# A change to a kernel

A Trainium2 kernel in Tile. Each change is traced through the code before it is run; then its result is given, and at the end why.

## The inputs

From the reference program:

~~~python
D_MODEL = 2048
BATCH = 1
SEQ = 512
DEPTH = 1
HEAD_DIM = 128
N_MIX_HEADS = D_MODEL // HEAD_DIM
A_HEADS = N_MIX_HEADS // 4
B_HEADS = (N_MIX_HEADS - A_HEADS) // 2
C_HEADS = N_MIX_HEADS - A_HEADS - B_HEADS
A_DK = HEAD_DIM
A_DV = HEAD_DIM
A_W = A_HEADS * A_DK
B_W = B_HEADS * HEAD_DIM
C_W = C_HEADS * HEAD_DIM
MIX_W = A_W + B_W + C_W
IN_SPLITS = [A_W, A_W, A_W, A_W, B_W, B_W, B_W, B_HEADS, C_W, C_W, C_W]
IN_COLS = sum(IN_SPLITS)
A_CHUNK = 64
B_Q_BLOCK = 128
C_BLOCK = 256
C_TOPK = 3
C_Q_BLOCK = 64
D_FF = 5632
CONV_W = 3
PLE_DIM = 256
EPS = 1e-6
TINY = 1e-30
NEG = -1e30
kernel_name = "hymba_style_hgrn2_fox_moba_hybrid"
_drawn_inputs = setup_inputs
def setup_inputs(seed: int = 0) -> dict:
    key = jax.random.key(seed)
    ks = jax.random.split(key, 21)
    f32 = jnp.float32
    def nrm(k, shape, scale):
        return jax.random.normal(k, shape, f32) * scale
    return {
        "x": nrm(ks[0], (BATCH, SEQ, D_MODEL), 1.0),
        "p": nrm(ks[1], (DEPTH, BATCH, SEQ, PLE_DIM), 1.0),
        "attn_norm": 1.0 + nrm(ks[2], (DEPTH, D_MODEL), 0.02),
        "w_in": nrm(ks[3], (DEPTH, D_MODEL, IN_COLS), D_MODEL ** -0.5),
        "fox_bf": nrm(ks[4], (DEPTH, B_HEADS), 0.1),
        "lb_logits": nrm(ks[5], (DEPTH, A_W), 0.1),
        "hgrn_onorm": 1.0 + nrm(ks[6], (DEPTH, A_DV), 0.02),
        "fox_qnorm": 1.0 + nrm(ks[7], (DEPTH, HEAD_DIM), 0.02),
        "fox_knorm": 1.0 + nrm(ks[8], (DEPTH, HEAD_DIM), 0.02),
        "moba_qnorm": 1.0 + nrm(ks[9], (DEPTH, HEAD_DIM), 0.02),
        "moba_knorm": 1.0 + nrm(ks[10], (DEPTH, HEAD_DIM), 0.02),
        "w_out": nrm(ks[11], (DEPTH, MIX_W, D_MODEL), MIX_W ** -0.5),
        "ffn_norm": 1.0 + nrm(ks[12], (DEPTH, D_MODEL), 0.02),
        "w_gate": nrm(ks[13], (DEPTH, D_MODEL, D_FF), D_MODEL ** -0.5),
        "w_up": nrm(ks[14], (DEPTH, D_MODEL, D_FF), D_MODEL ** -0.5),
        "conv_w": nrm(ks[15], (DEPTH, CONV_W, D_FF), CONV_W ** -0.5),
        "conv_b": nrm(ks[16], (DEPTH, D_FF), 0.01),
        "w_down": nrm(ks[17], (DEPTH, D_FF, D_MODEL), D_FF ** -0.5),
        "ple_norm": 1.0 + nrm(ks[18], (DEPTH, D_MODEL), 0.02),
        "w_ple_gate": nrm(ks[19], (DEPTH, D_MODEL, D_MODEL), D_MODEL ** -0.5),
        "w_ple_proj": nrm(ks[20], (DEPTH, PLE_DIM, D_MODEL), PLE_DIM ** -0.5),
    }
def setup_inputs(seed=0):
    import zlib
    import numpy as np
    out = dict(_drawn_inputs(seed))
    spreads = {}
    factors = {'attn_norm': 4.015,
     'fox_bf': 4.382,
     'hgrn_onorm': 8.0,
     'fox_qnorm': 8.0,
     'fox_knorm': 8.0,
     'moba_qnorm': 8.0,
     'moba_knorm': 8.0,
     'ffn_norm': 11.855,
     'conv_b': 32.2,
     'ple_norm': 200.0,
     'p': 8.0,
     'w_ple_gate': 8.0,
     'w_ple_proj': 8.0}
    for name, (base, spread) in spreads.items():
        noise = np.random.default_rng([zlib.crc32(name.encode()), seed]).standard_normal(out[name].shape)
        drawn = base * np.exp(spread * noise) if base else spread * noise
        out[name] = __import__('jax').numpy.asarray(drawn.astype(out[name].dtype))
    for name, factor in factors.items():
        out[name] = (out[name] * factor).astype(out[name].dtype)
    return out
~~~

## The kernel

This version passes the check below. Parts that the changes do not touch are left out, as marked.

~~~python
import math
from contextlib import ExitStack
import concourse.bass as bass
import concourse.tile as tile
from concourse import mybir
from concourse._compat import with_exitstack
from concourse.masks import make_identity
F32 = mybir.dt.float32
F32R = mybir.dt.float32r
I32 = mybir.dt.int32
AF = mybir.ActivationFunctionType
ALU = mybir.AluOpType
AX = mybir.AxisListType
P = 128
T = 512
NT = T // P
D = 2048
KT = D // P
NB = 512
A_H, B_H, C_H = 4, 6, 6
D_FF = 5632
NJ = D_FF // NB
PLE = 256
EPS = 1e-6
TINY = 1e-30
NEG = -1e30
QSCALE = 128 ** -0.5
AQ, AFC, AI, AG = 0, 512, 1024, 1536
BQ, BK, BV, BF_ = 2048, 2816, 3584, 4352
# ... lines 30 to 42 stand in the diff
    ctx: ExitStack,
    tc: tile.TileContext,
    x, p, attn_norm, w_in, fox_bf, lb_logits, hgrn_onorm, fox_qnorm, fox_knorm,
    moba_qnorm, moba_knorm, w_out, ffn_norm, w_gate, w_up, conv_w, conv_b, w_down,
    ple_norm, w_ple_gate, w_ple_proj, out,
):
    nc = tc.nc
    PE, ACT, DVE, POOL, SP = nc.tensor, nc.scalar, nc.vector, nc.gpsimd, nc.sync
    x, p, out = x[0], p[0, 0], out[0]
# ... lines 52 to 65 stand in the diff
        return f"{s}_{uid[0]}"
    def page(s="pg", dt=F32):
        return pages.tile([P, NB], dt, tag="pg", name=name(s))
    def small(s="sm"):
        return spool.tile([P, 16], F32, tag="sm", name=name(s))
    def const(shape, s, dt=F32):
        return cpool.tile(shape, dt, tag=s, name=s)
    def mbank():
        return mpsum.tile([P, NB], F32, tag="m", name=name("m"))
    ident = const([P, P], "ident")
    make_identity(nc, ident)
    ones = const([P, P], "ones")
    POOL.memset(ones, 1.0)
    neghalf = const([P, 16], "neghalf")
    POOL.memset(neghalf, -0.5)
    warm = const([P, 1], "warm")
    def rsqrt(y, a, n):
        t = small("nt")
        POOL.tensor_tensor(y[:, :n], a[:, :n], neghalf[:, :n], op=ALU.pow)
        POOL.tensor_tensor(t[:, :n], y[:, :n], y[:, :n], op=ALU.mult)
        POOL.tensor_tensor(t[:, :n], t[:, :n], a[:, :n], op=ALU.mult)
        POOL.tensor_scalar(t[:, :n], t[:, :n], -0.5, 1.5, op0=ALU.mult, op1=ALU.add)
        POOL.tensor_tensor(y[:, :n], y[:, :n], t[:, :n], op=ALU.mult)
    groups = []
    bg = []
    later = []
    def tick():
        for g in list(bg):
            try:
                next(g)
            except StopIteration:
                bg.remove(g)
    def after(gen):
        def g():
            yield
            yield from gen
        bg.append(g())
    def drain(*gens):
        for g in gens:
            while g in bg:
                try:
                    next(g)
# ... lines 108 to 197 stand in the diff
            tick()
    def rows_to_columns(parts, t):
        n = sum(r for _, r in parts)
        raw = page("rows")
        POOL.memset(raw[:, :P], 0.0)
        o = 0
        for ap, r in parts:
            SP.dma_start(raw[o : o + r, :P], ap)
            o += r
        for _ in range(10):
            yield
        ps = mbank()
        PE.transpose(ps[:, :P], raw[:, :P], ident)
        yield
        DVE.tensor_copy(t, ps[:, :n])
        yield
    def rows(ap, r):
        return ap.rearrange("o (r c) -> (o r) c", c=P) if r > 1 else ap
    xp = [[None] * 4 for _ in range(4)]
    xk = [None] * 4
    def load_xk(kt):
        xk[kt] = page("x").rearrange("p (t c) -> p t c", t=4)
        SP.dma_start(xk[kt], x[:, kt * P : kt * P + P].rearrange("(t p) c -> p t c", p=P))
    def load_x(c):
        for t in range(NT):
            xp[t][c] = page("x")
            SP.dma_start(xp[t][c], x[t * P : t * P + P, c * NB : c * NB + NB])
    g_attn = const([P, KT], "g_attn")
    gains = const([P, 41], "gains")
    def load_g_attn():
        load_xk(0)
        raw = page("ga")
# ... lines 230 to 232 left out
        ps = mbank()
# ... lines 234 to 247 left out
    g_ffn, g_ple, lbl = gains[:, 0:KT], gains[:, KT : 2 * KT], gains[:, 32:36]
    g_on, g_fq, g_fk, g_mq, g_mk = (gains[:, 36 + i : 37 + i] for i in range(5))
    state = {}
    class Act:
        def __init__(self, gain):
            self.gain = gain
            self.h, self.l = [None] * KT, [None] * KT
            self.ss = const([P, 4, 7], name("ss"))
            POOL.memset(self.ss, 0.0)
            self.rstd = const([P, 4], name("rstd"))
            self.rb = None
            self.done = 0
            self.stats = 0
        def get(self, kt):
            return self.h[kt], self.l[kt]
        def turn(self, kt, src):
            c, o = kt // 4, (kt % 4) * P
            ps = mbank()
            for t in range(NT):
                s = src[t][c][:, o : o + P] if c or src is not xp else xk[kt][:, t, :]
                PE.transpose(ps[:, t * P : t * P + P], s, ident)
            self.h[kt], self.l[kt] = page("ah", F32R), page("al", F32R)
            gk = self.gain[:, kt : kt + 1]
            ACT.activation(self.h[kt], ps, AF.Copy, scale=gk)
            DVE.scalar_tensor_tensor(
                self.l[kt], ps, gk, self.h[kt].bitcast(F32), op0=ALU.mult, op1=ALU.subtract
            )
            self.done += 1
        def stat(self, t, c, src):
            junk = page("junk")
            ACT.activation(junk, src[t][c], AF.Square, accum_out=self.ss[:, t, 3 + c : 4 + c])
        def finish(self):
            a = small("a")
            DVE.tensor_reduce(a[:, :4], self.ss, axis=AX.X, op=ALU.add)
            POOL.tensor_scalar(a[:, :4], a[:, :4], 1.0 / D, EPS, op0=ALU.mult, op1=ALU.add)
            rsqrt(self.rstd, a, 4)
            self.stats = 1
        def broadcast(self):
            dg = page("dg")
            for t in range(NT):
                DVE.tensor_scalar(dg[:, t * P : t * P + P], ident, self.rstd[:, t : t + 1], None, op0=ALU.mult)
            yield
            yield
# ... lines 291 to 297 stand in the diff
            for t in range(NT):
                self.stat(t, c, src)
                yield
        def turn_gen(self, src, c):
            yield
            for k in range(4):
                self.turn(4 * c + k, src)
                yield
        def finish_gen(self, rb):
            self.finish()
            yield
            if rb:
                yield from self.broadcast()
                yield
    aT, cT, eT = Act(g_attn), Act(g_ffn), Act(g_ple)
    def need_turned(act):
        def need(kts):
            while act.done <= kts[-1]:
                assert bg
                tick()
        return need
    lb, oml = const([P, A_H], "lb"), const([P, A_H], "oml")
    def lower_bounds():
# ... lines 321 to 323 left out
        DVE.tensor_tensor(e[:, :n], lbl, m[:, :n], op=ALU.subtract)
# ... lines 325 to 333 left out
    def level_masks():
        for h in (1, 2, 4, 8, 16, 32, 64):
            nb = 64 // h
# ... lines 337 to 347 left out
            key = len(lvl) % 2
            if key == 0:
                state["mi"] = pages.tile([P, NB], I32, tag="pg", name=name("mi"))
# ... lines 351 to 359 left out
        DVE.tensor_tensor(a_q[b], ps, aT.rb, op=ALU.mult)
# ... lines 361 to 363 left out
        DVE.tensor_tensor(z, ps, aT.rb, op=ALU.mult)
        ACT.activation(f, z, AF.Sigmoid)
        ACT.activation(k, z, AF.Sigmoid, scale=-1.0)
        DVE.tensor_scalar(f, f, oml[:, b : b + 1], lb[:, b : b + 1], op0=ALU.mult, op1=ALU.add)
        DVE.tensor_scalar(f, f, TINY, None, op0=ALU.max)
# ... lines 369 to 376 left out
    def hgrn(heads):
        for h in heads:
# ... lines 379 to 450 left out
            sq, st, rs = page("asq"), small("ast"), small("ars")
# ... lines 452 to 472 left out
    units = [
        dict(heads=[("C", 0), ("C", 1), ("B", 4), ("B", 5)]),
        dict(heads=[("B", 0), ("B", 1), ("B", 2), ("B", 3)]),
        dict(heads=[("C", 2), ("C", 3), ("C", 4), ("C", 5)]),
# ... lines 477 to 479 left out
        for kind, i in heads:
# ... lines 481 to 497 left out
        ACT.activation(a, a, AF.Exp, scale=-1.0)
        ACT.activation(a, a, AF.Ln, bias=1.0)
        DVE.tensor_scalar(m, z, 0.0, None, op0=ALU.min)
# ... lines 501 to 513 left out
        ps = mbank()
# ... lines 515 to 522 left out
        ps = mbank()
# ... lines 524 to 531 left out
        POOL.iota(di, pattern=[[1, NB]], base=-(NB - P), channel_multiplier=-1)
# ... lines 533 to 538 left out
    def evac_qk(u, key):
        def evac(b, ps):
            t = page("nat")
            ACT.copy(t, ps)
            u.setdefault(key, [None] * 4)[b] = t
            if b == 3:
                g = prep(u, key)
                u["prep" + key] = g
                bg.append(g)
        return evac
    def evac_v(u, lo, n, gates=False, last=True):
        def evac(b, ps):
            v = u.setdefault("v", [None] * 4)
            if v[b] is None:
                v[b] = (page("vh", F32R), page("vl", F32R))
            r = aT.rstd[:, b : b + 1]
            vh, vl = (t[:, lo : lo + n] for t in v[b])
            ACT.activation(vh, ps[:, :n], AF.Copy, scale=r)
            DVE.scalar_tensor_tensor(vl, ps[:, :n], r, vh.bitcast(F32), op0=ALU.mult, op1=ALU.subtract)
            if gates:
                DVE.scalar_tensor_tensor(
                    fox["z"][:, b, :], ps[:, n : n + B_H], aT.rstd[:, b : b + 1], fox["bf"],
                    op0=ALU.mult, op1=ALU.add,
                )
            if b == 3:
                if gates:
                    bg.append(fox_gates())
                if last:
                    u["vdone"] = True
        return evac
    def prep(u, key):
        nat = u[key]
        heads = u["heads"]
        st, c = small("qst"), small("qc")
# ... lines 573 to 579 left out
        rb = aT.rstd.unsqueeze(2).to_broadcast([P, 4, 4])
# ... lines 581 to 585 left out
        POOL.tensor_tensor(cv, cv, rb, op=ALU.mult)
# ... lines 587 to 596 left out
        for h in range(4):
# ... lines 598 to 602 left out
            kind = heads[h][0]
# ... lines 604 to 620 left out
    def attention(u):
        heads = u["heads"]
        tiles = [(h, i) for h in range(4) for i in range(NT)]
        S, Pt, Tp, pts, hv, pvs = {}, {}, {}, {}, {}, {}
        sums, parts = {}, {}
        def setup(h):
            kind, idx = heads[h]
# ... lines 628 to 637 left out
        def split(h):
            parts[h] = []
            for t in (u["qT"][h], u["kT"][h]):
                th, tl = page("th", F32R), page("tl", F32R)
                ACT.copy(th, t)
                DVE.tensor_tensor(tl, t, th.bitcast(F32), op=ALU.subtract)
                parts[h] += [th, tl]
        def gate(h):
            kind, idx = heads[h]
# ... lines 647 to 655 left out
        def bias(n):
            h, i = tiles[n]
            kind, idx = heads[h]
# ... lines 659 to 666 left out
            else:
                sl = 2.0 ** (-8.0 * (idx + 1) / C_H)
# ... lines 669 to 710 left out
        def turned(n):
# ... lines 712 to 715 left out
            src = Tp.pop(n)[:, : (i + 1) * P].rearrange("p (j t) -> p j t", t=P)
            ACT.copy(ph, src)
            DVE.tensor_tensor(pl, src, ph.bitcast(F32), op=ALU.subtract)
        def pv(h):
# ... lines 720 to 723 left out
            for j in range(NT):
                o = pvs[h][:, j * P :]
                vh, vl = (t[:, h * P : h * P + P] for t in u["v"][j])
# ... lines 727 to 729 left out
        def finish(h):
            kind, idx = heads[h]
            kt = (A_H if kind == "B" else A_H + B_H) + idx
# ... lines 733 to 743 left out
        for n in range(len(tiles) + 3):
# ... lines 745 to 760 left out
            if n < len(tiles):
# ... lines 762 to 764 left out
                if i == 3 and h < 3:
                    split(h + 1)
            if n >= 5 and (n - 5) % 4 == 0:
                yield from pv((n - 5) // 4)
            yield
    def split_mix(kts):
        for kt in kts:
            mixh[kt], mixl[kt] = page("mh", F32R), page("ml", F32R)
            ACT.copy(mixh[kt], mix[kt])
            DVE.tensor_tensor(mixl[kt], mix[kt], mixh[kt].bitcast(F32), op=ALU.subtract)
            mix[kt] = None
            yield
    hp = [[None] * 4 for _ in range(4)]
    def load_h(c):
        for t in range(NT):
            hp[t][c] = page("h")
            SP.dma_start(hp[t][c], x[t * P : t * P + P, c * NB : c * NB + NB])
            yield
    def evac_o1(c):
        def evac(b, ps):
            DVE.tensor_tensor(hp[b][c], ps, hp[b][c], op=ALU.add)
        return evac
    def evac_o2(c):
# ... lines 788 to 796 stand in the diff
            yield from act.finish_gen(rb)
    conv = {}
    gg = {}
    hid = {}
    def conv_constants():
        r = lambda ap: ap.rearrange("o (r c) -> (o r) c", c=P)
        n = D_FF // P
        conv["w01"], conv["w2b"] = const([P, 2 * n], "cw01"), const([P, 2 * n], "cw2b")
        yield from rows_to_columns([(r(conv_w[0][0:1]), n), (r(conv_w[0][1:2]), n)], conv["w01"])
        yield
        yield from rows_to_columns([(r(conv_w[0][2:3]), n), (r(conv_b), n)], conv["w2b"])
        yield
    def conv_col(k, ct):
        n = D_FF // P
# ... lines 811 to 855 stand in the diff
        pt = [page("p") for _ in range(2)]
        for t in range(NT):
            SP.dma_start(pt[t // 2][:, (t % 2) * PLE : (t % 2) * PLE + PLE], p[t * P : t * P + P, :])
        yield
        yield
        for k in range(2):
            ps = mbank()
            for t in range(NT):
                o = (t % 2) * PLE + k * P
                PE.transpose(ps[:, t * P : t * P + P], pt[t // 2][:, o : o + P], ident)
            ph[k], pl[k] = page("ph", F32R), page("pl", F32R)
# ... lines 867 to 877 stand in the diff
            m = NB // 2 if (b, c) == (3, 3) else NB
            for o in range(0, NB, m):
                s, sg = slice(o, o + m), page("sg")
                ACT.activation(sg[:, s], ps[:, s], AF.Sigmoid, scale=eT.rstd[:, b : b + 1])
                DVE.tensor_tensor(sg[:, s], sg[:, s], q[:, s], op=ALU.mult)
                DVE.tensor_tensor(sg[:, s], sg[:, s], hp[b][c][:, s], op=ALU.add)
                SP.dma_start(out[b * P : b * P + P, c * NB + o : c * NB + o + m], sg[:, s])
        return evac
    allk = list(range(KT))
    krow = lambda kt: kt * P
    need_a = need_turned(aT)
    def once(fn):
        done = []
        def need(kts):
            if not done:
                done.append(1)
                fn()
        return need
    first = [[0], [1], [2], [3], [4, 5], [6, 7], [8, 9, 10, 11], [12, 13, 14, 15]]
    groups.append(Group(2, w_in, krow, [(AI, NB)], aT.get, allk, evac_ai, need=need_a, kgs=first))
    groups.append(Group(1, w_in, krow, [(AQ, NB)], aT.get, allk, evac_aq))
    groups.append(Group(1, w_in, krow, [(AFC, NB)], aT.get, allk, evac_af))
    def evac_ag_last(b, ps):
        evac_ag(b, ps)
        if b == 3:
            state["ag"] = 1
    groups.append(Group(2, w_in, krow, [(AG, NB)], aT.get, allk, evac_ag_last))
    for n, u in enumerate(units):
        heads = u["heads"]
        need = None
        if n == 0:
            need = once(lambda: bg.extend([fox_constants(), moba_constants()]))
        if n == 2:
            vneed = once(lambda: (drain(*state["A"]), bg.append(split_mix([0, 1, 2, 3]))))
        groups.append(Group(2, w_in, krow, columns(heads, BQ, CQ), aT.get, allk, evac_qk(u, "q"), need=need))
        groups.append(Group(2, w_in, krow, columns(heads, BK, CK), aT.get, allk, evac_qk(u, "k")))
        if n == 0:
            groups.append(
                Group(2, w_in, krow, [(BV + 4 * P, 2 * P + B_H)], aT.get, allk, evac_v(u, 256, 256, True, False), kpg=8, kpc=4)
            )
            groups.append(Group(2, w_in, krow, [(CV, 2 * P)], aT.get, allk, evac_v(u, 0, 256), kpg=8, kpc=4))
        else:
            groups.append(
                Group(2, w_in, krow, columns(heads, BV, CV), aT.get, allk, evac_v(u, 0, NB), need=vneed if n == 2 else None)
            )
    units[1]["split"] = units[2]["split"] = True
    mk = lambda kt: (mixh[kt], mixl[kt])
    order1 = [0, 1, 2, 3, 8, 9, 10, 11, 4, 5, 6, 7]
    for c in range(4):
        def need(kts, c=c):
            if c == 0 and kts[0] == 0:
                drain(units[0]["attn"])
                bg.append(split_mix([8, 9, 10, 11]))
                bg.append(load_h(0))
            if c == 0 and kts[0] == 4:
                drain(units[1]["attn"])
            while c == 0 and mixh[kts[-1]] is None:
                tick()
            if c < 3 and kts[0] == 8:
# ... lines 937 to 967 stand in the diff
        load_xk(1)
        advance_dma(2)
        load_xk(2)
        advance_dma(3)
        load_xk(3)
        advance_split(1)
        aT.turn(0, xp)
        def stat_k(kt):
            sq = page("sq")
            ACT.activation(sq, xk[kt].rearrange("p t c -> p (t c)"), AF.Square)
            DVE.tensor_reduce(aT.ss[:, :, kt], sq.rearrange("p (t c) -> p t c", t=4), axis=AX.X, op=ALU.add)
        plan = {}
        def at(n, fn, *args):
            plan.setdefault(n, []).append((fn, args))
        for i in (1, 2, 3):
            at(4 * i - 3, aT.turn, i, xp)
            at(4 * i - 3, load_x, i)
        for i in range(4):
            at(12 + 2 * i, aT.turn, 4 + i, xp)
            at(13 + 2 * i, stat_k, i)
        for i in range(8):
            at(20 + i, aT.turn, 8 + i, xp)
        for i, n in enumerate((20, 21, 22, 23, 24, 24, 25, 25, 26, 26, 27, 27)):
            at(n, aT.stat, i % 4, 1 + i // 4, xp)
# ... lines 992 to 1005 left out
def kernel(**inputs):
# ... lines 1007 to 1013 left out
    for name in _INS:
        a = _np.ascontiguousarray(inputs[name])
        arrays[f"in_{name}_dram"] = a
        args.append(nc.dram_tensor(f"in_{name}_dram", a.shape, _mybir.dt.from_np(a.dtype), kind="ExternalInput").ap())
    for i, (shape, dtype) in enumerate(_OUTS):
        dt = _mybir.dt.from_np(_np.dtype(dtype))
        args.append(nc.dram_tensor(f"out_{i}_dram", shape, dt, kind="ExternalOutput").ap())
# ... lines 1021 to 1025 left out
~~~

## The check

Each version is built for the chip and then run in the instruction-level simulator with its race detector on. The run must end, and the outputs must be finite and agree with the reference within bounds. A version can fail by a data race, a semaphore race, a deadlock, NaN or inf, wrong values, a read of memory that it has not written, or a refusal by the build. The simulator fills memory that was never written with NaN and refuses most reads of bytes that still belong to an earlier tile. Tile gives a tile its slot at its first write; tiles of one tag take their slots in the order in which the code first writes them, while other ready work may be reordered; a deadlock over slots is found when the kernel is built.

## Change 1, to the kernel above

~~~diff
--- before.py
+++ after.py
@@ -30,13 +30,14 @@
 CQ, CK, CV = 4358, 5126, 5894
 CHUNK = 1056
 class Group:
-    def __init__(self, form, w, rows, cols, act, kts, evac, need=None, kpg=4, kpc=2, kgs=None):
+    def __init__(self, form, w, rows, cols, act, kts, evac, need=None, kpg=4, kpc=2, kgs=None, banks="gggg"):
         self.form, self.w, self.rows, self.cols, self.act = form, w, rows, cols, act
         self.n = sum(n for _, n in cols)
         self.evac = evac
         self.need = need
         self.kgs = kgs or [kts[i : i + kpg] for i in range(0, len(kts), kpg)]
         self.kpc = kpc
+        self.banks = banks
         self.ps = None
 @with_exitstack
 def hybrid_layer_kernel(
@@ -52,14 +53,21 @@
     w_in, w_out, w_gate, w_up = w_in[0], w_out[0], w_gate[0], w_up[0]
     w_down, w_ple_gate, w_ple_proj = w_down[0], w_ple_gate[0], w_ple_proj[0]
     wpool = ctx.enter_context(tc.tile_pool(name="wpool", bufs=4))
-    pages = ctx.enter_context(tc.tile_pool(name="pages", bufs=67))
+    pages = ctx.enter_context(tc.tile_pool(name="pages", bufs=69))
     cpool = ctx.enter_context(tc.tile_pool(name="cpool", bufs=1))
     spool = ctx.enter_context(tc.tile_pool(name="spool", bufs=40))
-    bpool = ctx.enter_context(tc.tile_pool(name="bpool", bufs=1))
     dpool = ctx.enter_context(tc.tile_pool(name="dpool", bufs=1, space=bass.MemoryType.DRAM))
     gpsum = ctx.enter_context(tc.tile_pool(name="gpsum", bufs=4, space=bass.MemoryType.PSUM))
     mpsum = ctx.enter_context(tc.tile_pool(name="mpsum", bufs=4, space=bass.MemoryType.PSUM))
+    bctx = ExitStack()
+    bpool = bctx.enter_context(tc.tile_pool(name="bpool", bufs=1))
     ctx.enter_context(tc.manual_schedule())
+    xp_ = {}
+    def open_xpool():
+        bctx.close()
+        xp_["p"] = ctx.enter_context(tc.tile_pool(name="xpool", bufs=2, reuse_waits="tile"))
+    def xtile(tag):
+        return xp_["p"].tile([P, 1024], F32, tag=tag, name=name(tag))
     uid = [0]
     def name(s):
         uid[0] += 1
@@ -108,90 +116,228 @@
                 except StopIteration:
                     bg.remove(g)
     chunks = []
-    wstate = {"dma": 0, "split": 0}
-    class Chunk:
-        pass
-    def chunk_dma(c):
-        g = c.g
-        c.raw = wpool.tile([P, CHUNK], F32, tag="raw", name=name("raw"), bufs=3)
-        v = c.raw[:, : c.nk * g.n].rearrange("p (k n) -> p k n", k=c.nk)
-        o = 0
-        r0 = g.rows(c.kts[0])
-        for c0, n in g.cols:
-            SP.dma_start(
-                v[:, :, o : o + n],
-                g.w[r0 : r0 + c.nk * P, c0 : c0 + n].rearrange("(k p) n -> p k n", p=P),
-            )
-            o += n
-    def chunk_split(c):
-        m = c.nk * c.g.n
+    wstate = {"dma": 0, "split": 0, "pre": 0, "raws": 0}
+    def raw_tile():
+        wstate["raws"] += 1
+        return wpool.tile([P, CHUNK], F32, tag="raw", name=name("raw"), bufs=3)
+    def split_into(c, src, m):
         c.h = wpool.tile([P, CHUNK], F32R, tag="wh", name=name("wh"), bufs=4)
         c.l = wpool.tile([P, CHUNK], F32R, tag="wl", name=name("wl"), bufs=4)
-        ACT.copy(c.h[:, :m], c.raw[:, :m])
-        DVE.tensor_tensor(c.l[:, :m], c.raw[:, :m], c.h[:, :m].bitcast(F32), op=ALU.subtract)
-        c.raw = None
-    def advance_dma(upto):
+        ACT.copy(c.h[:, :m], src)
+        DVE.tensor_tensor(c.l[:, :m], src, c.h[:, :m].bitcast(F32), op=ALU.subtract)
+    class Chunk:
+        raw_need = 1
+        look = 3
+        def __init__(self, g, kts):
+            self.g, self.kts, self.nk = g, kts, len(kts)
+        def dma(self):
+            g = self.g
+            self.raw = raw_tile()
+            v = self.raw[:, : self.nk * g.n].rearrange("p (k n) -> p k n", k=self.nk)
+            o = 0
+            r0 = g.rows(self.kts[0])
+            for c0, n in g.cols:
+                SP.dma_start(
+                    v[:, :, o : o + n],
+                    g.w[r0 : r0 + self.nk * P, c0 : c0 + n].rearrange("(k p) n -> p k n", p=P),
+                )
+                o += n
+        def pre(self):
+            pass
+        def split(self):
+            m = self.nk * self.g.n
+            split_into(self, self.raw[:, :m], m)
+            self.raw = None
+            wstate["raws"] -= 1
+    class Pair:
+        def __init__(self, w, ct, dst):
+            self.w, self.ct, self.dst = w, ct, dst
+        def block(self, t, r, c):
+            n0 = (self.ct + c) * P
+            v = self.w.rearrange("(m r p) n -> r p m n", r=2, p=P)[r]
+            SP.dma_start(t[:, :1024].rearrange("p (m n) -> p m n", m=8), v[:, :, n0 : n0 + P])
+    OPERAND = dict(P1="A11", P2="A12", P3="S4", P4="A22", P5="S1", P6="S2", P7="S3")
+    class Product:
+        look = 4
+        def __init__(self, pair, kind):
+            self.pair, self.kind = pair, kind
+            self.raw_need = 1 if kind in ("P1", "P5", "P2") else 0
+        def dma(self):
+            p_ = self.pair
+            if self.kind == "P1":
+                p_.b11 = raw_tile()
+                p_.block(p_.b11, 0, 0)
+            elif self.kind == "P5":
+                p_.b12 = raw_tile()
+                p_.block(p_.b12, 0, 1)
+            elif self.kind == "P6":
+                p_.b22 = xtile("b22")
+                p_.block(p_.b22, 1, 1)
+            elif self.kind == "P2":
+                p_.b21 = raw_tile()
+                p_.block(p_.b21, 1, 0)
+        def pre(self):
+            p_, n = self.pair, 1024
+            if self.kind == "P5":
+                p_.t1 = xtile("T")
+                DVE.tensor_tensor(p_.t1, p_.b12[:, :n], p_.b11[:, :n], op=ALU.subtract)
+                wstate["raws"] -= 1
+            elif self.kind == "P6":
+                p_.t2 = xtile("T")
+                DVE.tensor_tensor(p_.t2, p_.b22, p_.t1, op=ALU.subtract)
+            elif self.kind == "P7":
+                p_.t3 = xtile("T")
+                DVE.tensor_tensor(p_.t3, p_.b22, p_.b12[:, :n], op=ALU.subtract)
+                wstate["raws"] -= 1
+            elif self.kind == "P4":
+                DVE.tensor_tensor(p_.t2, p_.b21[:, :n], p_.t2, op=ALU.subtract)
+                wstate["raws"] -= 1
+        def split(self):
+            p_ = self.pair
+            src = dict(
+                P1=lambda: p_.b11, P2=lambda: p_.b21, P3=lambda: p_.b22, P4=lambda: p_.t2, P5=lambda: p_.t1,
+                P6=lambda: p_.t2, P7=lambda: p_.t3,
+            )[self.kind]()
+            split_into(self, src[:, :1024], 1024)
+    def advance_dma(upto, must=False):
         while wstate["dma"] < min(upto, len(chunks)):
-            chunk_dma(chunks[wstate["dma"]])
+            c = chunks[wstate["dma"]]
+            if wstate["raws"] + c.raw_need > 3:
+                assert not must
+                return
+            c.dma()
             wstate["dma"] += 1
     def advance_split(upto):
         while wstate["split"] < min(upto, len(chunks)):
-            advance_dma(wstate["split"] + 1)
-            chunk_split(chunks[wstate["split"]])
+            n = wstate["split"]
+            advance_dma(n + 1, True)
+            ahead = n + 2 if n + 1 < len(chunks) and isinstance(chunks[n + 1], Product) else n + 1
+            advance_dma(ahead, True)
+            while wstate["pre"] < min(ahead, len(chunks)):
+                chunks[wstate["pre"]].pre()
+                wstate["pre"] += 1
+            chunks[n].split()
             wstate["split"] += 1
-            advance_dma(wstate["split"] + 3)
+            advance_dma(n + 1 + chunks[n].look)
+    def run_group(g, i, kts, cs, nxt):
+        last = i == len(g.kgs) - 1
+        if g.need:
+            g.need(kts)
+        advance_split(cs[-1].i + 1)
+        nb = len(g.banks)
+        if i == 0:
+            g.ps = [None] * nb
+        for b in range(nb):
+            if b < len(nxt):
+                advance_split(nxt[b].i + 1)
+            if i == 0:
+                g.ps[b] = gpsum.tile([P, NB], F32, tag="g", name=name("g")) if g.banks[b] == "g" else mbank()
+            ps = g.ps[b]
+            n = min(g.n, NB)
+            cc, t = b // 4, b % 4
+            for c in cs:
+                vh = c.h[:, : c.nk * g.n].rearrange("p (k n) -> p k n", k=c.nk)
+                vl = c.l[:, : c.nk * g.n].rearrange("p (k n) -> p k n", k=c.nk)
+                for k, kt in enumerate(c.kts):
+                    ah, al = g.act(kt)
+                    st = i == 0 and kt == kts[0]
+                    sp = last and kt == kts[-1]
+                    if g.form == 1:
+                        wh, wl = vh[:, k, b * P : b * P + P], vl[:, k, b * P : b * P + P]
+                        PE.matmul(ps, wh, ah, start=st, stop=False)
+                        PE.matmul(ps, wh, al, start=False, stop=False)
+                        PE.matmul(ps, wl, ah, start=False, stop=sp)
+                    else:
+                        o = ps[:, :n]
+                        th, tl = ah[:, t * P : t * P + P], al[:, t * P : t * P + P]
+                        ch, cl = vh[:, k, cc * NB : cc * NB + n], vl[:, k, cc * NB : cc * NB + n]
+                        PE.matmul(o, th, ch, start=st, stop=False)
+                        PE.matmul(o, th, cl, start=False, stop=False)
+                        PE.matmul(o, tl, ch, start=False, stop=sp)
+            while later:
+                later.pop(0)()
+            if last:
+                later.append(lambda g=g, b=b, ps=ps: g.evac(b, ps))
+            tick()
+        if last:
+            g.ps = None
+    def run_product(c):
+        p_, kind = c.pair, c.kind
+        if c.need:
+            c.need()
+        advance_split(c.i + 3)
+        m = T // 2
+        if kind == "P1":
+            p_.x = gpsum.tile([P, NB], F32, tag="g", name=name("x"))
+        elif kind == "P2":
+            p_.y = mbank()
+        elif kind == "P5":
+            p_.z = mbank()
+        ps = dict(P1="x", P6="x", P7="x", P4="x", P2="y", P5="z", P3="z")[kind]
+        ps = getattr(p_, ps)[:, :m]
+        st = kind in ("P1", "P2", "P5")
+        vh = c.h[:, :1024].rearrange("p (k n) -> p k n", k=8)
+        vl = c.l[:, :1024].rearrange("p (k n) -> p k n", k=8)
+        for k in range(8):
+            ah, al = sop[OPERAND[kind], k]
+            PE.matmul(ps, vh[:, k, :], ah, start=st and k == 0, stop=False, skip_group_check=not st)
+            PE.matmul(ps, vh[:, k, :], al, start=False, stop=False, skip_group_check=not st)
+            PE.matmul(ps, vl[:, k, :], ah, start=False, stop=k == 7, skip_group_check=not st)
+            if k == 3:
+                tick()
+        while later:
+            later.pop(0)()
+        later.append(lambda: evac_product(p_, kind))
+        tick()
+    def evac_product(p_, kind):
+        m = T // 2
+        x = p_.x[:, :m]
+        if kind == "P1":
+            p_.s = [page("ps") for _ in range(2)]
+            p_.u = [page("pu") for _ in range(2)]
+            p_.s1, p_.s2, p_.s3 = p_.s[0][:, :m], p_.s[0][:, m:], p_.s[1][:, :m]
+            ACT.copy(p_.s1, x)
+        elif kind == "P6":
+            ACT.copy(p_.s2, x)
+        elif kind == "P2":
+            DVE.tensor_tensor(p_.u[0][:, :m], p_.y[:, :m], p_.s1, op=ALU.add)
+        elif kind == "P7":
+            ACT.copy(p_.s3, x)
+            DVE.tensor_tensor(p_.u[1][:, m:], p_.z[:, :m], p_.s3, op=ALU.add)
+        elif kind == "P4":
+            ACT.copy(p_.u[0][:, m:], x)
+        elif kind == "P3":
+            DVE.tensor_tensor(p_.u[1][:, :m], p_.z[:, :m], p_.s2, op=ALU.add)
+            bg.append(store_pair(p_))
+    def store_pair(p_):
+        for c in range(2):
+            yield
+            yield
+            SP.dma_start(p_.dst(p_.ct + c), p_.u[c])
+    sop = {}
     def run_groups(on_start=None):
         flat = []
         for g in groups:
+            if isinstance(g, Product):
+                g.i = len(chunks)
+                chunks.append(g)
+                flat.append((g, 0, None, [g]))
+                continue
             for i, kts in enumerate(g.kgs):
                 cs = []
                 for a in range(0, len(kts), g.kpc):
-                    c = Chunk()
-                    c.g, c.kts, c.nk = g, kts[a : a + g.kpc], len(kts[a : a + g.kpc])
+                    c = Chunk(g, kts[a : a + g.kpc])
                     c.i = len(chunks)
                     chunks.append(c)
                     cs.append(c)
                 flat.append((g, i, kts, cs))
         on_start()
         for n, (g, i, kts, cs) in enumerate(flat):
-            last = i == len(g.kgs) - 1
-            if g.need:
-                g.need(kts)
-            advance_split(cs[-1].i + 1)
             nxt = flat[n + 1][3] if n + 1 < len(flat) else []
-            if i == 0:
-                g.ps = [None] * 4
-            for b in range(4):
-                if b < len(nxt):
-                    advance_split(nxt[b].i + 1)
-                if i == 0:
-                    g.ps[b] = gpsum.tile([P, NB], F32, tag="g", name=name("g"))
-                ps = g.ps[b]
-                for c in cs:
-                    vh = c.h[:, : c.nk * g.n].rearrange("p (k n) -> p k n", k=c.nk)
-                    vl = c.l[:, : c.nk * g.n].rearrange("p (k n) -> p k n", k=c.nk)
-                    for k, kt in enumerate(c.kts):
-                        ah, al = g.act(kt)
-                        st = i == 0 and kt == kts[0]
-                        sp = last and kt == kts[-1]
-                        if g.form == 1:
-                            wh, wl = vh[:, k, b * P : b * P + P], vl[:, k, b * P : b * P + P]
-                            PE.matmul(ps, wh, ah, start=st, stop=False)
-                            PE.matmul(ps, wh, al, start=False, stop=False)
-                            PE.matmul(ps, wl, ah, start=False, stop=sp)
-                        else:
-                            o = ps[:, : g.n]
-                            th, tl = ah[:, b * P : b * P + P], al[:, b * P : b * P + P]
-                            PE.matmul(o, th, vh[:, k, :], start=st, stop=False)
-                            PE.matmul(o, th, vl[:, k, :], start=False, stop=False)
-                            PE.matmul(o, tl, vh[:, k, :], start=False, stop=sp)
-                while later:
-                    later.pop(0)()
-                if last:
-                    later.append(lambda g=g, b=b, ps=ps: g.evac(b, ps))
-                tick()
-            if last:
-                g.ps = None
+            if isinstance(g, Product):
+                run_product(g)
+            else:
+                run_group(g, i, kts, cs, nxt)
         while later:
             later.pop(0)()
         while bg:
@@ -291,7 +437,7 @@
             ps = mbank()
             for t in range(NT):
                 PE.matmul(ps[:, t * P : t * P + P], ones, dg[:, t * P : t * P + P], start=True, stop=True)
-            self.rb = page("rb")
+            self.rb = page("rb") if self is aT else const([P, NB], "rb")
             yield
             DVE.tensor_copy(self.rb, ps)
         def stat_gen(self, src, c):
@@ -788,9 +934,78 @@
         def evac(b, ps):
             DVE.tensor_tensor(hp[b][c], ps, hp[b][c], op=ALU.add)
             if b == 3:
-                bg.append(cT.turn_gen(hp, c))
-                bg.append(stats_then(cT, c, True))
+                state["h"] = c
+                if c == 0:
+                    bg.append(operands_all())
+                bg.append(stats_store(c))
         return evac
+    def operands_all():
+        for c in range(4):
+            while state["h"] < c:
+                yield
+            yield from operands(c)
+    def stats_store(c):
+        for t in range(NT):
+            cT.stat(t, c, hp)
+            yield
+        while state.get("operands", -1) < c:
+            yield
+        for t in range(NT):
+            hd[t, c] = dpool.tile([P, NB], F32, tag=name("hd"), name=name("hd"))
+            SP.dma_start(hd[t, c], hp[t][c])
+        if c == 3:
+            yield from cT.finish_gen(True)
+    hd = {}
+    def operands(c):
+        m = T // 2
+        at = [xtile("T").rearrange("p (i t) -> p i t", i=2) for _ in range(2)]
+        for k in range(4):
+            kt = 4 * c + k
+            ps = mbank()
+            for t in range(NT):
+                PE.transpose(ps[:, t * P : t * P + P], hp[t][c][:, k * P : k * P + P], ident)
+            ACT.activation(at[k % 2][:, k // 2, :], ps, AF.Copy, scale=g_ffn[:, kt : kt + 1])
+            if k % 2:
+                yield
+        a11, a21 = at[0][:, :, :m], at[0][:, :, m:]
+        a12, a22 = at[1][:, :, :m], at[1][:, :, m:]
+        def temp(a, b, op):
+            t = page("st").rearrange("p (i t) -> p i t", i=2)
+            DVE.tensor_tensor(t, a, b, op=op)
+            return t
+        def high(key, src):
+            h = page("sh", F32R).rearrange("p (i t) -> p i t", i=2)
+            ACT.copy(h, src)
+            return key, src, h
+        def low(key, src, h):
+            l = page("sl", F32R).rearrange("p (i t) -> p i t", i=2)
+            DVE.tensor_tensor(l, src, h.bitcast(F32), op=ALU.subtract)
+            for i in range(2):
+                sop[key, 2 * c + i] = h[:, i, :], l[:, i, :]
+        p1 = high("A11", a11)
+        s1 = temp(a21, a22, ALU.add)
+        p5 = high("S1", s1)
+        low(*p1)
+        s2 = temp(s1, a11, ALU.subtract)
+        p6 = high("S2", s2)
+        low(*p5)
+        p2 = high("A12", a12)
+        low(*p6)
+        yield
+        s3 = temp(a11, a21, ALU.subtract)
+        p7 = high("S3", s3)
+        low(*p2)
+        p4 = high("A22", a22)
+        low(*p7)
+        s4 = temp(a12, s2, ALU.subtract)
+        p3 = high("S4", s4)
+        low(*p4)
+        low(*p3)
+        state["operands"] = c
+        yield
+    def need_operands():
+        while state.get("operands") != 3:
+            tick()
     def stats_then(act, c, rb):
         yield from act.stat_gen(hp, c)
         if c == 3:
@@ -811,45 +1026,96 @@
         if k < 2:
             return conv["w01"][:, k * n + ct : k * n + ct + 1]
         return conv["w2b"][:, (k - 2) * n + ct : (k - 2) * n + ct + 1]
-    def evac_gate(j):
+    gd, ud = {}, {}
+    def pair_dst(d):
+        def dst(ct):
+            d[ct] = dpool.tile([P, T], F32, tag=name("gu"), name=name("gu"))
+            return d[ct]
+        return dst
+    NC = D_FF // P
+    cur = {"kt": -1}
+    gp = {}
+    def gated_load():
+        for kt in range(NC):
+            while kt > cur["post"] + 2 or kt not in gd or kt not in ud:
+                yield
+            g, u = page("g"), page("u")
+            SP.dma_start(g, gd[kt])
+            SP.dma_start(u, ud[kt])
+            gp[kt] = g, u
+            yield
+    def gated(kt):
+        g, u = gp.pop(kt)
+        z = page("z")
+        DVE.tensor_tensor(z, g, cT.rb, op=ALU.mult)
+        ACT.activation(g, z, AF.Identity, scale=conv_col(2, kt), bias=conv_col(3, kt))
+        yield
+        DVE.scalar_tensor_tensor(
+            g[:, 1:], z[:, : T - 1], conv_col(1, kt), g[:, 1:], op0=ALU.mult, op1=ALU.add
+        )
+        DVE.scalar_tensor_tensor(
+            g[:, 2:], z[:, : T - 2], conv_col(0, kt), g[:, 2:], op0=ALU.mult, op1=ALU.add
+        )
+        ACT.activation(g, g, AF.Gelu_apprx_tanh)
+        yield
+        DVE.tensor_tensor(u, g, u, op=ALU.mult)
+        hid_raw[kt] = u
+        yield from hid_split(kt)
+    hid_raw = {}
+    def hid_split(kt):
+        u = hid_raw[kt]
+        hh, hl = page("hh", F32R), page("hl", F32R)
+        ACT.copy(hh, u)
+        yield
+        DVE.tensor_tensor(hl, u, hh.bitcast(F32), op=ALU.subtract)
+        hid[kt] = hh, hl
+        yield
+    def gated_all():
+        for kt in range(NC):
+            while kt > cur["kt"] + 4 or kt not in gp:
+                yield
+            cur["post"] = kt
+            bg.append(gated(kt))
+            yield
+            yield
+            yield
+    def split_all():
+        for kt in range(NC):
+            while kt > cur["kt"] + 4:
+                yield
+            bg.append(hid_split(kt))
+            yield
+            yield
+            yield
+    def load_h2(cs):
+        for c in cs:
+            for t in range(NT):
+                hp[t][c] = page("h")
+                SP.dma_start(hp[t][c], hd[t, c])
+                yield
+    def need_hidden(kts):
+        while kts[-1] not in hid:
+            assert bg
+            tick()
+        cur["kt"] = kts[-1]
+    def evac_down(cs):
         def evac(b, ps):
-            ct = 4 * j + b
-            z, y = page("z"), page("y")
-            DVE.tensor_tensor(z, ps, cT.rb, op=ALU.mult)
-            ACT.activation(y, z, AF.Identity, scale=conv_col(2, ct), bias=conv_col(3, ct))
-            gg[j, b] = y
-            def rest():
-                DVE.scalar_tensor_tensor(
-                    y[:, 1:], z[:, : T - 1], conv_col(1, ct), y[:, 1:], op0=ALU.mult, op1=ALU.add
-                )
-                DVE.scalar_tensor_tensor(
-                    y[:, 2:], z[:, : T - 2], conv_col(0, ct), y[:, 2:], op0=ALU.mult, op1=ALU.add
-                )
-                yield
-                ACT.activation(y, y, AF.Gelu_apprx_tanh)
-                POOL.tensor_tensor(y, y, cT.rb, op=ALU.mult)
-                yield
-            after(rest())
+            c, t = cs[b // 4], b % 4
+            DVE.scalar_tensor_tensor(
+                hp[t][c], ps, cT.rstd[:, t : t + 1], hp[t][c], op0=ALU.mult, op1=ALU.add
+            )
+            if t == 3:
+                bg.append(stats_then(eT, c, False))
+                turns.append(c)
+                if c == 2:
+                    bg.append(turn_all())
         return evac
-    def evac_up(j):
-        def evac(b, ps):
-            y = gg.pop((j, b))
-            DVE.tensor_tensor(y, ps, y, op=ALU.mult)
-            hh, hl = page("hh", F32R), page("hl", F32R)
-            ACT.copy(hh, y)
-            hid[4 * j + b] = (hh, hl)
-            def rest():
-                DVE.tensor_tensor(hl, y, hh.bitcast(F32), op=ALU.subtract)
-                yield
-            after(rest())
-        return evac
-    def evac_down(j, c):
-        def evac(b, ps):
-            DVE.tensor_tensor(hp[b][c], ps, hp[b][c], op=ALU.add)
-            if b == 3 and j == NJ - 1:
-                bg.append(eT.turn_gen(hp, c))
-                bg.append(stats_then(eT, c, False))
-        return evac
+    turns = []
+    def turn_all():
+        for c in range(4):
+            while c not in turns:
+                yield
+            yield from eT.turn_gen(hp, c)
     ph, pl = [None] * 2, [None] * 2
     pp = {}
     def load_p():
@@ -867,11 +1133,22 @@
             ACT.copy(ph[k], ps)
             DVE.tensor_tensor(pl[k], ps, ph[k].bitcast(F32), op=ALU.subtract)
             yield
+    ppd = {}
     def evac_pp(c):
         def evac(b, ps):
+            t = xtile("b22")[:, :NB] if c < 2 else page("ppe")
+            if b % 2 == 0:
+                ACT.copy(t, ps)
+            else:
+                DVE.tensor_copy(t, ps)
+            ppd[b, c] = dpool.tile([P, NB], F32, tag=name("ppd"), name=name("ppd"))
+            SP.dma_start(ppd[b, c], t)
+        return evac
+    def load_pp(c):
+        for b in range(NT):
             pp[b, c] = page("pp")
-            ACT.copy(pp[b, c], ps)
-        return evac
+            SP.dma_start(pp[b, c], ppd[b, c])
+            yield
     def evac_ple(c):
         def evac(b, ps):
             q = pp.pop((b, c))
@@ -937,31 +1214,61 @@
                 bg.append(load_h(c + 1))
         groups.append(Group(2, w_out, krow, [(c * NB, NB)], mk, order1, evac_o1(c), need=need))
     for c in range(4):
-        need = once(lambda: (drain(units[2]["attn"]), bg.append(conv_constants()))) if c == 0 else None
+        need = None
+        if c == 0:
+            need = once(lambda: (drain(units[2]["attn"]), open_xpool(), bg.append(conv_constants())))
+        elif c == 2:
+            need = once(lambda: bg.append(load_p()))
         groups.append(Group(2, w_out, krow, [(c * NB, NB)], mk, [12, 13, 14, 15], evac_o2(c), need=need))
-    def ffn1(j, w, evac):
-        groups.append(
-            Group(1, w, krow, [(j * NB, NB)], cT.get, allk, evac(j), need=need_turned(cT) if j == 0 else None)
-        )
-    def ffn2(j):
-        rows_ = lambda kt: kt * P
-        for c in range(4):
-            groups.append(
-                Group(2, w_down, rows_, [(c * NB, NB)], hid.__getitem__, [4 * j + k for k in range(4)], evac_down(j, c))
-            )
-    ffn1(0, w_gate, evac_gate)
-    ffn1(0, w_up, evac_up)
-    for j in range(1, NJ):
-        ffn1(j, w_gate, evac_gate)
-        ffn2(j - 1)
-        if j == NJ - 1:
-            groups[-1].need = once(lambda: bg.append(load_p()))
-        ffn1(j, w_up, evac_up)
     for c in range(4):
         groups.append(Group(2, w_ple_proj, krow, [(c * NB, NB)], lambda kt: (ph[kt], pl[kt]), [0, 1], evac_pp(c)))
-    ffn2(NJ - 1)
+    pairs = []
+    for q in range(NC // 2):
+        pairs.append(Pair(w_gate, 2 * q, pair_dst(gd)))
+        pairs.append(Pair(w_up, 2 * q, pair_dst(ud)))
+    order = [(0, "P1")]
+    for r in range(len(pairs)):
+        if r < len(pairs) - 1:
+            order += [(r, "P5"), (r, "P6"), (r, "P2"), (r, "P7"), (r + 1, "P1"), (r, "P4"), (r, "P3")]
+        else:
+            order.insert(-1, (r, "P5"))
+            order.insert(-1, (r, "P6"))
+            order += [(r, "P7"), (r, "P2"), (r, "P4"), (r, "P3")]
+    for r, kind in order:
+        if r < len(pairs):
+            c = Product(pairs[r], kind)
+            c.need = None
+            groups.append(c)
+            if (r, kind) == (0, "P1"):
+                c.need = need_operands
+            if (r, kind) == (len(pairs) - 1, "P6"):
+                def begin_down():
+                    cur["post"] = -1
+                    bg.extend([gated_load(), gated_all()])
+                c.need = begin_down
+    for cs in ((0, 1), (2, 3)):
+        def need(kts, cs=cs):
+            if kts[0] == 0:
+                cur["kt"] = -1
+                if cs[0]:
+                    hid.clear()
+                    bg.append(split_all())
+            if kts[0] == NC - 6:
+                bg.append(load_h2(cs))
+            if cs[0] and kts[0] == NC - 2:
+                bg.append(load_pp(0))
+            need_hidden(kts)
+        groups.append(
+            Group(2, w_down, krow, [(cs[0] * NB, 2 * NB)], hid.__getitem__, list(range(NC)), evac_down(cs),
+                  need=need, kpg=2, kpc=1, banks="mmmmgggg")
+        )
+    need_e = need_turned(eT)
     for c in range(4):
-        groups.append(Group(2, w_ple_gate, krow, [(c * NB, NB)], eT.get, allk, evac_ple(c), need=need_turned(eT)))
+        def need(kts, c=c):
+            if c < 3 and kts[0] == 8:
+                bg.append(load_pp(c + 1))
+            need_e(kts)
+        groups.append(Group(2, w_ple_gate, krow, [(c * NB, NB)], eT.get, allk, evac_ple(c), need=need))
     def start():
         load_g_attn()
         advance_dma(1)
~~~

### Trace

1. The diff, in order.
- `Group` gains `banks`.
- `pages` goes 67→69. `bpool` moves to its own stack; `open_xpool` closes it and opens `xpool` (tags `T`, `b22`, 2 slots each, 4 KiB).
- Chunk code becomes `Chunk`, `Pair`, `Product`, with a `raws` counter over 3 `raw` slots and a `pre` stage.
- `run_group` takes 4 or 8 banks. `run_product` and `evac_product` use 256-column tiles x (gpsum), y and z (mpsum).
- `self.rb` is a const for cT.
- `operands`, `stats_store` fill `sop` and spill `hp` to DRAM `hd`.
- Gate/up results go to DRAM `gd`/`ud`; `gated`, `hid_split`, a two-pass down projection and `ppd` spills follow.
- The schedule of groups and needs changes.

2. Algebra. In `operands`, `at[k % 2][:, k // 2, :]` sorts kt by parity, and token halves give A11, A21 (even) and A12, A22 (odd). `"(m r p) n -> r p m n"` with r=2 makes block row 2m+r, the same parity. `sop[key, 2*c+i]` holds kt=4c+2i(+1), so m=2c+i, matching k in 0..7. With T2=B22−T1 and P4's operand B21−T2 (sign flipped), x holds P1, P1+P6, +P7, +P4. Then u[0] = P2+P1 and x; u[1] = z(P5+P3)+s2 and z(P5)+s3. These are Winograd's C11, C21, C12, C22. Values close.

3. Can an accumulation overtake its evacuation? Evacuations run from `later` after the next product's matmuls. Order before the tail, from pair 0: P1 P5 P6 P2 P7 P1' P4 P3. P1's copy is emitted in P5 for pair 0 and in the previous pair's P4 for later pairs, before P6; P6's in P2, before P7; P7's read of x and z in P1', before P4 and P3. Tail: both inserts land before the previous P3, giving P1'' P4' P5'' P6'' P3' P7'' P2'' P4'' P3''. P1'' evacuates in P4', P6'' in P3', P7'' in P2''. Every write follows the read in program order, and Tile makes the semaphores. The bits: only P1, P2 and P5 start, each in its own bank. Page "PSUM — Partial Sum Buffer" of the Trainium skill states that a matmul without the first flag adds where the bit is set; those bits were set by P1 and P5 on the same columns.

4. `raws`. b11 is counted out in P5.pre, b12 in P7.pre, b21 in P4.pre. Run: P5.pre leaves b12; P2 makes 2, P1' 3. Splitting P2 runs P7.pre (2), so P5' fits; splitting P1' runs P4.pre (2), so P2' fits later. The forced loads find a slot: P5' is forced at P3's split, after both. In the tail P3' runs P7''.pre and P2'' runs P4''.pre, so D0 fits. At P1's split P5.pre decrements before b11 is read by that split, but the next optional load follows `chunks[n].split()`. No assert trips.

5. Tag `T`. `operands` takes two per c. P5.pre for pair 0 runs at the split of P1, before `need_operands`. Would t1 take a slot while operands(3) still wants two? `state["h"]` becomes c at bank 0 of the following group, and `operands` has four yields, thus one group per c; operands(3) runs at banks 0..3 of the first `w_ple_proj` group. P1's split comes at bank 0 of the fourth. Safe by two groups.

6. `T` in the loop: t3 follows t1's readers (P5.split, P6.pre); the next t1 at P3's split follows P4.split. Tail: P5''.pre is emitted at the split of P4', before `t2'` is read by that split. Does t1'' land on t2'? t3' was last read by P7'.split, already emitted, so one of two slots is free. The allocator takes slots from a free pool, so t1'' takes t3's. A strict rotation would close a cycle here, but `pages`, with lifetimes as mixed as `sop` and junk, could not work under rotation. The residual doubt stays with `reuse_waits="tile"`, whose code is not printed.

7. Tag `b22`: b22(0) is loaded at the split of the fourth projection chunk, with evac_pp(1) bank 3 taking the other slot briefly. b22(1) is requested after P1' splits, while b22(0) awaits P3; the other slot is then free once its store finishes. b22(2) comes after P3(0). Closes.

8. Pages. `sop` is 7·4·2=56. At operands(3): 56, ph/pl 4, hp column 3 is 4, the `rows` page of `conv_constants` 1, leaving 4 for st temps and junk, each released by instructions already emitted or emitted in the same step. Products: s and u are 4 per pair, two pairs 8, sum 64, plus a pair being stored 2 → 66. Tail: begin_down fires in P6'', when A11 and S1 (16 pages) have had their last matmuls. Down pass 1: `hid_raw` keeps 44 u, hid about 12, hp 8, leaving 5 for g and z. At kts[0]=38 the u count reaches at most 44 while hid of earlier kts frees, so a wait is on emitted work. Pass 2 shrinks.

9. PSUM in down: `banks="mmmmgggg"` holds all eight. Does any background work ask `mbank()`? `gated`, splits and loads do not. `turn_all` starts at c==2, t==3, evacuated at bank 4 of the last step, after m banks 0..3 have been evacuated. At pass 1 bank 0 z'' is still unread until `later`, but four m slots leave one free; the next pass's b0 was evacuated earlier too.

10. Producers. ph: `load_p` starts at third `evac_o2` group and finishes in four ticks, before `ph[kt]` is read. `gated_load` checks `kt not in gd or kt not in ud`, set with the store; Tile orders the DRAM load behind it. `hd` is stored after operands; `load_h2` spreads 8 loads over one step of 8 ticks, with three steps in hand. `need_hidden` lets gated run to cur+4, and kts of two fit. hid is cleared only at pass 2, when all pass-1 matmuls are emitted. cT.rb is written from finish_gen during the projections, before gated.

11. Scaling: gate takes rb before conv; up's rstd is applied per token in `evac_down`, legal since it is linear. DVE reads one PSUM operand in each evacuation; no POOL touches PSUM; partitions start at 0.

12. Space: pages 138 KiB, wpool 11·4.125=45.4, spool 2.5, visible consts about 5, xpool 16: about 207 KiB before hidden consts. The total cannot be formed since const lines are left out; `bpool`'s own size freed at `bctx.close()` bounds the overlay only if it was at least 16.

13. Weighed: no step reached a fault. The riskiest new access is t1'' at the tail, closed by t3's last reader `split_into` in P7'. Space and `reuse_waits` are the open doubts. A pass is expected.

Verdict before the run: it passes the check (chance of passing: 75 in 100).

### Result

The version passed the check. It also gave the right result on a Trainium2 chip.

## Why change 1 passed

A near version deadlocked:

~~~text
DeadlockException: Deadlock detected!
Tile b22_1442_7644 (needed by I-7645, InstDMACopy from kernel.py::158) is waiting for a slot of tag 'b22' of pool 'xpool' (bufs=2); all of that tag's slots are held by b22_1431_7606, b22_1437_7630.
Tile g_1457_7694 (needed by I-7695, InstMatmult from kernel.py::254) is waiting for a slot of tag 'g' of pool 'gpsum' (bufs=4); all of that tag's slots are held by g_1443_7646, g_1446_7658, g_1448_7667, g_1451_7677.
If the tiles on a line above must be live at the same time, raise bufs= for their tag or give some of them another tag.
  line 1328, in kernel: with _tile.TileContext(nc) as tc:
~~~

From that version to this one (the hunks that bear on the fault; 2 others are left out):

~~~diff
--- before.py
+++ after.py
@@ -1137,21 +1137,16 @@
     def evac_pp(c):
         def evac(b, ps):
+            t = xtile("b22")[:, :NB] if c < 2 else page("ppe")
             if b % 2 == 0:
-                pp["t"] = xtile("b22")
-                ACT.copy(pp["t"][:, :NB], ps)
+                ACT.copy(t, ps)
             else:
-                t = pp["t"]
-                DVE.tensor_copy(t[:, NB:], ps)
-                ppd[c, b // 2] = dpool.tile([P, 2 * NB], F32, tag=name("ppd"), name=name("ppd"))
-                d = ppd[c, b // 2]
-                def store():
-                    yield
-                    SP.dma_start(d, t)
-                after(store())
+                DVE.tensor_copy(t, ps)
+            ppd[b, c] = dpool.tile([P, NB], F32, tag=name("ppd"), name=name("ppd"))
+            SP.dma_start(ppd[b, c], t)
         return evac
     def load_pp(c):
         for b in range(NT):
             pp[b, c] = page("pp")
-            SP.dma_start(pp[b, c], ppd[c, b // 2][:, (b % 2) * NB : (b % 2) * NB + NB])
+            SP.dma_start(pp[b, c], ppd[b, c])
             yield
     def evac_ple(c):
~~~

The tightest place is tag `b22`, two slots, shared by `evac_pp` and the P6 load `p_.b22 = xtile("b22")`. Splitting the fourth projection chunk calls `advance_dma(n + 1 + chunks[n].look)` with `look = 3`, which reaches P1, P5 and P6. That split is emitted at bank 0 of the third projection group, before the bank's `later` flush and `tick()`. By then `evac_pp(1)` has run for banks 0 to 2, and `SP.dma_start(ppd[b, c], t)` was emitted inside each call. Both slots therefore come free through instructions that precede the load.

The near version filled one tile from two banks and stored it through `after(store())`. At the same split the first tile's store was still one tick away, and the second tile lacked its bank 3 half and its store. The message fits: `b22_1442_7644`, wanted by a DMA, waits on `b22_1431_7606` and `b22_1437_7630`, likely those two tiles. The `g` line likely follows, since `evac_pp(2)` there also wanted `b22`; now `c < 2` keeps it on `page("ppe")`.

The deciding rule comes from the code and message: the instructions that release a slot must not stand behind the one that waits for it. The near version gave no program, so nothing of it reached a chip.

The trace in hindsight. The forecast was right. Step 7 decided it: it places the load "at the split of the fourth projection chunk", which the code confirms, and, for the later load b22(1), frees the other slot "once its store finishes". It does not show that the stores of banks 1 and 2 are already emitted there, which is the point that separates the two versions. Step 13 ranked the tail `T` tile above it; that recount also holds, since t1'' can take t3's slot. The pass settles the space doubt of step 12, which rested on left-out const lines, and the doubt of step 6 about `reuse_waits="tile"`, whose code is not printed. "hid about 12" in step 8 is an estimate.

To carry over. When short-lived staging tiles share a tag with prefetched loads, find the exact call that emits the prefetch and check that a slot comes free for it: that the last read, write or store of at least one holder is emitted before it, counting ticks for deferred stores.
